# The low-part split of the projection weights, its engine and its place in the step order

A Trainium2 kernel in raw Bass, reviewed for correctness before it was run.

## The reference

~~~python
import math
import jax, jax.numpy as jnp
from jax import lax
import numpy as np
D_MODEL = 1024
BATCH = 1
SEQ = 512
DEPTH = 1
DEC_BATCH = 1
DEC_SEQ = 256
PAST_LEN = 128
DIL_PAIRS = ((128, 1), (512, 4), (2048, 16))
N_DIL_GROUPS = 3
A_HEADS_PER_GROUP = 4
A_HEADS = N_DIL_GROUPS * A_HEADS_PER_GROUP
A_HEAD_DIM = 64
A_QKV = A_HEADS * A_HEAD_DIM
A_OUT = A_HEADS_PER_GROUP * A_HEAD_DIM
Q_BLOCK = 128
NEG_INF = -1e30
N_REL_BUCKETS = 32
REL_MAX_DISTANCE = 1024
GLA_HEADS = 4
GLA_K_WIDTH = D_MODEL // 2
GLA_V_WIDTH = D_MODEL
GLA_DK = GLA_K_WIDTH // GLA_HEADS
GLA_DV = GLA_V_WIDTH // GLA_HEADS
GATE_RANK = 16
GATE_TAU = 16.0
GLA_CHUNK = 64
N_GROUPS = 4
EXPERTS_PER_GROUP = 8
N_EXPERTS = N_GROUPS * EXPERTS_PER_GROUP
EXPERT_FF = 256
TOP_K_INNER = 2
EPS = 1e-6
SPLITS = (A_QKV, A_QKV, A_QKV, GLA_K_WIDTH, GLA_K_WIDTH, GLA_V_WIDTH, GLA_V_WIDTH, GATE_RANK, GATE_RANK, D_MODEL, D_MODEL)
IN_WIDTH = sum(SPLITS)
kernel_name = 'hybrid_dilated_gla_hmoe_encoder'
def rmsnorm(x, g):
    xf = x.astype(jnp.float32)
    r = xf * lax.rsqrt(jnp.mean(xf * xf, axis=-1, keepdims=True) + EPS)
    return (r * g.astype(jnp.float32)).astype(x.dtype)
def t5_buckets(rel):
    nb = N_REL_BUCKETS // 2
    max_exact = nb // 2
    ret = (rel > 0).astype(np.int64) * nb
    n = np.abs(rel)
    large = max_exact + (np.log(np.maximum(n, 1) / max_exact) / math.log(REL_MAX_DISTANCE / max_exact) * (nb - max_exact)).astype(np.int64)
    large = np.minimum(large, nb - 1)
    return (ret + np.where(n < max_exact, n, large)).astype(np.int32)
def dilated_group_attention(q, k, v, bias, rel):
    B, S, H, Dh = q.shape
    rel_j = jnp.asarray(rel, jnp.int32)
    nblk = S // Q_BLOCK
    q_blocks = q.reshape(B, nblk, Q_BLOCK, H, Dh).swapaxes(0, 1)
    scale = A_HEAD_DIM ** -0.5
    bias_f = bias.astype(jnp.float32)[None, :, None, :]
    def one_block(args):
        i, q_blk = args
        pos = i * Q_BLOCK + jnp.arange(Q_BLOCK, dtype=jnp.int32)
        kpos = pos[:, None] + rel_j[None, :]
        valid = (kpos >= 0) & (kpos < S)
        idx = jnp.clip(kpos, 0, S - 1)
        k_g = k[:, idx]
        v_g = v[:, idx]
        s = jnp.einsum('bqhd,bqjhd->bhqj', q_blk, k_g).astype(jnp.float32) * scale + bias_f
        s = jnp.where(valid[None, None], s, NEG_INF)
        lse = jax.nn.logsumexp(s, axis=-1)
        p = jnp.exp(s - lse[..., None])
        o = jnp.einsum('bhqj,bqjhd->bqhd', p.astype(v.dtype), v_g)
        return o, lse.swapaxes(1, 2)
    o, lse = lax.map(one_block, (jnp.arange(nblk, dtype=jnp.int32), q_blocks))
    o = o.swapaxes(0, 1).reshape(B, S, H, Dh)
    lse = lse.swapaxes(0, 1).reshape(B, S, H)
    return o, lse
def gla_chunked(q, k, v, logg, strict):
    B, S, H, dk = q.shape
    dv = v.shape[-1]
    n = S // GLA_CHUNK
    q, k, v, logg = [t.reshape(B, n, GLA_CHUNK, H, t.shape[-1]) for t in (q, k, v, logg)]
    b = jnp.cumsum(logg, axis=2)
    b_last = b[:, :, -1:]
    q_in = q * jnp.exp(b)
    k_in = k * jnp.exp(-b)
    k_out = k * jnp.exp(b_last - b)
    scores = jnp.einsum('bnihd,bnjhd->bnhij', q_in, k_in)
    mask = jnp.tril(jnp.ones((GLA_CHUNK, GLA_CHUNK), dtype=bool), -1 if strict else 0)
    scores = jnp.where(mask, scores, 0.0)
    o_intra = jnp.einsum('bnhij,bnjhv->bnihv', scores, v)
    def step(state, xs):
        q_c, k_c, v_c, decay_c = xs
        o_c = jnp.einsum('bihd,bhdv->bihv', q_c, state)
        state = decay_c[..., None] * state + jnp.einsum('bjhd,bjhv->bhdv', k_c, v_c)
        return state, o_c
    xs = (q_in.swapaxes(0, 1), k_out.swapaxes(0, 1), v.swapaxes(0, 1), jnp.exp(b_last[:, :, 0]).swapaxes(0, 1))
    state0 = jnp.zeros((B, H, dk, dv), jnp.float32)
    _, o_inter = lax.scan(step, state0, xs)
    return (o_intra + o_inter.swapaxes(0, 1)).reshape(B, S, H, dv)
def hier_moe(h, w_rg, b_rg, w_re, b_re, w_eg, w_eu, w_ed):
    T = h.shape[0]
    g_logits = (h @ w_rg + b_rg).astype(jnp.float32)
    pg = jax.nn.softmax(g_logits, axis=-1)
    pg_top, g_sel = lax.top_k(pg, 1)
    e_logits = (h @ w_re + b_re).astype(jnp.float32).reshape(T, N_GROUPS, EXPERTS_PER_GROUP)
    e_logits = jnp.take_along_axis(e_logits, g_sel[:, :, None], axis=1)[:, 0]
    pe = jax.nn.softmax(e_logits, axis=-1)
    pe_top, e_sel = lax.top_k(pe, TOP_K_INNER)
    pe_top = pe_top / jnp.sum(pe_top, axis=-1, keepdims=True)
    weights = pg_top * pe_top
    gidx = g_sel * EXPERTS_PER_GROUP + e_sel
    gate = jnp.sum(jax.nn.one_hot(gidx, N_EXPERTS, dtype=jnp.float32) * weights[..., None], axis=1).astype(h.dtype)
    out = jnp.zeros_like(h)
    for e in range(N_EXPERTS):
        a = jax.nn.silu(h @ w_eg[e]) * (h @ w_eu[e])
        out = out + gate[:, e:e + 1] * (a @ w_ed[e])
    return out
def encoder_layer(x, norm_mix, w_in, rel_bias, w_gate_f, b_gate_f, w_gate_b, b_gate_b, gla_norm,
                  w_proj_a, w_proj_b, w_out, norm_moe, w_rg, b_rg, w_re, b_re, w_eg, w_eu, w_ed):
    B, S, _ = x.shape
    dt = x.dtype
    h = rmsnorm(x, norm_mix)
    proj = h @ w_in
    split_points = np.cumsum(SPLITS)[:-1].tolist()
    qa, ka, va, qb, kb, vb, og, gf, gb, ma, mb = jnp.split(proj, split_points, axis=-1)
    qa = qa.reshape(B, S, A_HEADS, A_HEAD_DIM)
    ka = ka.reshape(B, S, A_HEADS, A_HEAD_DIM)
    va = va.reshape(B, S, A_HEADS, A_HEAD_DIM)
    outs, lses = [], []
    for g, (win, dil) in enumerate(DIL_PAIRS):
        half = win // (2 * dil)
        rel = dil * np.arange(-half, half + 1)
        bucket = jnp.asarray(t5_buckets(rel))
        hs = slice(g * A_HEADS_PER_GROUP, (g + 1) * A_HEADS_PER_GROUP)
        bias = rel_bias[bucket][:, hs].T
        o, l = dilated_group_attention(qa[:, :, hs], ka[:, :, hs], va[:, :, hs], bias, rel)
        outs.append(o)
        lses.append(l)
    w_grp = jax.nn.softmax(jnp.stack(lses), axis=0)
    oa = jnp.sum(w_grp[..., None].astype(dt) * jnp.stack(outs), axis=0)
    ya = oa.reshape(B, S, A_OUT) @ w_proj_a
    f32 = jnp.float32
    qb = qb.reshape(B, S, GLA_HEADS, GLA_DK).astype(f32) * (GLA_DK ** -0.5)
    kb = kb.reshape(B, S, GLA_HEADS, GLA_DK).astype(f32)
    vb = vb.reshape(B, S, GLA_HEADS, GLA_DV).astype(f32)
    logg_f = (jax.nn.log_sigmoid((gf @ w_gate_f + b_gate_f).astype(f32)) / GATE_TAU).reshape(B, S, GLA_HEADS, GLA_DK)
    logg_b = (jax.nn.log_sigmoid((gb @ w_gate_b + b_gate_b).astype(f32)) / GATE_TAU).reshape(B, S, GLA_HEADS, GLA_DK)
    o_f = gla_chunked(qb, kb, vb, logg_f, False)
    flip = lambda t: jnp.flip(t, axis=1)
    o_b = flip(gla_chunked(flip(qb), flip(kb), flip(vb), flip(logg_b), True))
    ob = rmsnorm(o_f + o_b, gla_norm).reshape(B, S, GLA_V_WIDTH).astype(dt) * jax.nn.silu(og)
    yb = ob @ w_proj_b
    mix = jax.nn.sigmoid(ma) * ya + jax.nn.sigmoid(mb) * yb
    x = x + mix @ w_out
    hm = rmsnorm(x, norm_moe).reshape(B * S, D_MODEL)
    x = x + hier_moe(hm, w_rg, b_rg, w_re, b_re, w_eg, w_eu, w_ed).reshape(B, S, D_MODEL)
    return x
def setup_inputs(seed: int = 0) -> dict:
    key = jax.random.key(seed)
    ks = jax.random.split(key, 24)
    nrm = lambda k, shape, s: jax.random.normal(k, shape, jnp.float32) * s
    L = DEPTH
    return {
        'x_prompt': nrm(ks[0], (BATCH, SEQ, D_MODEL), 1.0),
        'x_sample': nrm(ks[1], (DEC_BATCH, DEC_SEQ, D_MODEL), 1.0),
        'norm_mix': 1.0 + nrm(ks[2], (L, D_MODEL), 0.02),
        'w_in': nrm(ks[3], (L, D_MODEL, IN_WIDTH), D_MODEL ** -0.5),
        'rel_bias': nrm(ks[4], (N_REL_BUCKETS, A_HEADS), 0.5),
        'w_gate_f': nrm(ks[5], (L, GATE_RANK, GLA_K_WIDTH), GATE_RANK ** -0.5),
        'b_gate_f': nrm(ks[6], (L, GLA_K_WIDTH), 0.1),
        'w_gate_b': nrm(ks[7], (L, GATE_RANK, GLA_K_WIDTH), GATE_RANK ** -0.5),
        'b_gate_b': nrm(ks[8], (L, GLA_K_WIDTH), 0.1),
        'gla_norm': 1.0 + nrm(ks[9], (L, GLA_DV), 0.02),
        'w_proj_a': nrm(ks[10], (L, A_OUT, D_MODEL), A_OUT ** -0.5),
        'w_proj_b': nrm(ks[11], (L, GLA_V_WIDTH, D_MODEL), GLA_V_WIDTH ** -0.5),
        'w_out': nrm(ks[12], (L, D_MODEL, D_MODEL), D_MODEL ** -0.5),
        'norm_moe': 1.0 + nrm(ks[13], (L, D_MODEL), 0.02),
        'w_router_group': nrm(ks[14], (L, D_MODEL, N_GROUPS), D_MODEL ** -0.5),
        'b_router_group': nrm(ks[15], (L, N_GROUPS), 0.01),
        'w_router_expert': nrm(ks[16], (L, D_MODEL, N_EXPERTS), D_MODEL ** -0.5),
        'b_router_expert': nrm(ks[17], (L, N_EXPERTS), 0.01),
        'w_exp_gate': nrm(ks[18], (L, N_EXPERTS, D_MODEL, EXPERT_FF), D_MODEL ** -0.5),
        'w_exp_up': nrm(ks[19], (L, N_EXPERTS, D_MODEL, EXPERT_FF), D_MODEL ** -0.5),
        'w_exp_down': nrm(ks[20], (L, N_EXPERTS, EXPERT_FF, D_MODEL), EXPERT_FF ** -0.5),
        'norm_final': 1.0 + nrm(ks[21], (D_MODEL,), 0.02),
    }
def reference(x_prompt, x_sample, norm_mix, w_in, rel_bias, w_gate_f, b_gate_f, w_gate_b, b_gate_b,
              gla_norm, w_proj_a, w_proj_b, w_out, norm_moe, w_router_group, b_router_group,
              w_router_expert, b_router_expert, w_exp_gate, w_exp_up, w_exp_down, norm_final):
    def trunk(x):
        for l in range(DEPTH):
            x = encoder_layer(x, norm_mix[l], w_in[l], rel_bias, w_gate_f[l], b_gate_f[l], w_gate_b[l],
                              b_gate_b[l], gla_norm[l], w_proj_a[l], w_proj_b[l], w_out[l], norm_moe[l],
                              w_router_group[l], b_router_group[l], w_router_expert[l], b_router_expert[l],
                              w_exp_gate[l], w_exp_up[l], w_exp_down[l])
        return rmsnorm(x, norm_final)
    y_prompt = trunk(x_prompt)
    y_sample = trunk(x_sample)
    return (y_prompt, y_sample)
_drawn_inputs = setup_inputs
def setup_inputs(seed=0):
    import zlib
    import numpy as np
    out = dict(_drawn_inputs(seed))
    spreads = {}
    factors = {'gla_norm': 3.179,
     'b_router_group': 53.866,
     'b_router_expert': 10.261,
     'norm_final': 7.541}
    for name, (base, spread) in spreads.items():
        noise = np.random.default_rng([zlib.crc32(name.encode()), seed]).standard_normal(out[name].shape)
        drawn = base * np.exp(spread * noise) if base else spread * noise
        out[name] = __import__('jax').numpy.asarray(drawn.astype(out[name].dtype))
    for name, factor in factors.items():
        out[name] = (out[name] * factor).astype(out[name].dtype)
    return out
~~~

## The kernel before

This version passed the check below.

Parts that the change does not touch are left out, as marked.

~~~python
from contextlib import ExitStack
import concourse.bass as bass
from concourse import mybir
F32, F32R, I32, U32 = mybir.dt.float32, mybir.dt.float32r, mybir.dt.int32, mybir.dt.uint32
ALU = mybir.AluOpType
ACT = mybir.ActivationFunctionType
AX = mybir.AxisListType
P = 128
D = 1024
KD = D // P
S_PROMPT, S_SAMPLE = 512, 256
T = S_PROMPT + S_SAMPLE
NT = T // P
HALF = T // 2
SEQS = ((0, S_PROMPT // P), (S_PROMPT // P, S_SAMPLE // P))
NG = 3
AH = 4
HD = 64
AW = AH * HD
GH = 4
DK, DV = 128, 256
CH = 64
NCH = T // CH
RANK = 16
NE, NGRP, EPG, FF = 32, 4, 8, 256
NR = NGRP + NE
WRING = 3
SGR = 4
OVER = 11
SLOTS = NE + OVER
OEVEN = OVER + OVER % 2
NEG = -1e30
EPS = 1e-6
NBK = 32
VEC = 3 * P
NV = 1 + 2 * (NG - 1)
ROW = AW + 2 * AH
SKIP = 4096
C_QA, C_KA, C_VA = 0, 768, 1536
C_QB, C_KB, C_VB, C_OG = 2304, 2816, 3328, 4352
C_GATE = 5376
C_MA, C_MB = 5408, 6432
BANKS = 8
BT = 3
GW = 256
class Jobs:
    def __init__(self):
        self.by, self.count = [], {"act": 0, "dve": 0}
        self.evac = []
    def new(self, engine):
        self.by.append(engine)
        self.count[engine] += 1
        self.evac.append(self.count[engine])
        return len(self.by) - 1
class Step:
    def __init__(self, kind=None, a=None, b=None, d=None, dest=None, first=None, g=None, h=None, half=None,
                 heads=None, i=None, k=None, ktiles=None, lo=None, n=None, nc=None, q=None, s=None, t=None,
                 u=None, width=None):
        self.kind, self.a, self.b, self.d, self.dest, self.first, self.g = kind, a, b, d, dest, first, g
        self.h, self.half, self.heads, self.i, self.k, self.ktiles, self.lo = h, half, heads, i, k, ktiles, lo
        self.n, self.nc, self.q, self.s, self.t, self.u, self.width = n, nc, q, s, t, u, width
        self.job = self.sc = self.pt = self.pv = self.hi = self.prev = self.seq = None
        self.which = {"kind": kind, "a": a, "d": d, "dest": dest, "first": first, "h": h, "i": i, "s": s}
def interleave(a, b):
    out, j = [], 0
    for i, s in enumerate(a):
        out.append(s)
        while j < len(b) and (j + 1) * len(a) <= (i + 1) * len(b) + len(b) - 1 and j * len(a) < (i + 1) * len(b):
            out.append(b[j])
            j += 1
    return out + b[j:]
def plan():
    steps = []
    S = Step
    def groups():
# ... lines 76 to 82 left out
        for m in range(4):
            g += [("ma", m), ("mb", m), ("pa", m), ("pb", m)]
        g += [("out", m) for m in range(4)]
        return g
    glist = groups()
    gnum = {g: n for n, g in enumerate(glist)}
    def proj(name, idx):
        n = gnum[name, idx]
        r = []
        if name in ("q", "k"):
            r = [S(kind="ws", g=n, b=b, s=s, dest=(name, idx)) for b in range(2) for s in range(2)]
        elif name == "gate":
            r = [S(kind="ws", g=n, b=0, s=s, dest=(name, idx)) for s in range(2)]
        elif name in ("qkb", "ma", "pa", "mb", "pb"):
            r = [S(kind="ws", g=n, b=b, s=s, dest=(name, idx)) for b in range(2) for s in range(2)]
        elif name == "v" and idx:
            stage = lambda i, half: [S(kind="vst", i=i, half=half, a=idx)] if i < NT else []
            r = stage(0, 0) + stage(0, 1)
            for i in range(NT):
# ... lines 102 to 155 left out
    for i in range(NT + 2):
        if i < NT:
            steps.append(S(kind="mix", i=i))
        if i >= 2:
            steps.append(S(kind="oaT", i=i - 2))
        steps += other[i:i + 1]
    def heavy(h):
        r = [S(kind="kot", h=h, q=q) for q in range(3)]
        for first, n in SEQS:
            nc_ = 2 * n
            r += [S(kind="state", h=h, first=first, nc=nc_, t=t, d=d) for t in range(nc_ - 1) for d in range(2)]
            for t in range(n + 1):
                if t < n:
                    r.append(S(kind="intra", h=h, i=first + t, first=first, n=n))
                if t:
                    r.append(S(kind="o", h=h, i=first + t - 1, first=first, n=n))
        return r
    steps += [S(kind=k, h=0) for k in ("soft", "cumul", "decay", "decay2")] + proj("qkb", 1)
    for h in range(GH):
        r = heavy(h)
        if h + 1 < GH:
            steps += [S(kind="z", h=h + 1, d=d, s=s) for d in range(2) for s in range(2)]
            r = r[0:3] + [S(kind="soft", h=h + 1)] + r[3:13] + [S(kind="cumul", h=h + 1)] + r[13:25] + [S(kind="decay", h=h + 1)] + r[25:]
            steps += interleave(r, proj("vb", h + 1))
            steps.append(S(kind="decay2", h=h + 1))
            steps += proj("qkb", h + 2) if h + 2 < GH else proj("og", 0)
        else:
            steps += interleave(r, proj("og", 1))
    steps.append(S(kind="gstat"))
    obT = lambda h: [S(kind="obT", h=h, i=i) for i in range(NT)]
    for h in (2, 3):
        r = proj("og", h)
        for i in range(NT):
            steps += [r[i], S(kind="ob", h=h, i=i)]
            if i % 2:
                steps.append(S(kind="ob", h=0, i=3 * (h - 2) + i // 2))
        steps += r[NT:]
    steps += interleave([S(kind="ob", h=1, i=i) for i in range(NT)] + obT(0) + obT(1) + obT(2) + obT(3), proj("ma", 0) + proj("mb", 0))
    for m in range(4):
        for name in ("ma", "mb", "pa", "pb") if m else ("pa", "pb"):
            steps += proj(name, m)
            if m == 3 and name == "mb":
                steps += [S(kind="mixT", k=k) for k in range(KD - 2)]
    steps += [S(kind="mixT", k=k) for k in range(KD - 2, KD)]
    steps += proj("out", 0) + proj("out", 1)
    r2, r3 = proj("out", 2), proj("out", 3)
    h2T = lambda i: [S(kind="h2T", i=i, half=h) for h in range(2)]
    for i in range(NT):
        steps.append(r2[i])
        if i >= 2:
            steps.append(S(kind="router", i=i - 2))
        if i == BT + 1:
            steps.append(S(kind="route", i=0))
        elif i == BT + 2:
            steps.append(S(kind="rank", i=0))
        steps += [r3[i], S(kind="norm2", i=i)]
        if i:
            steps += h2T(i - 1)
    steps += [S(kind="router", i=NT - 2)] + h2T(NT - 1) + [S(kind="router", i=NT - 1)]
    steps += [S(kind="route", i=1), S(kind="rank", i=1), S(kind="table")]
    jobs = Jobs()
    act_evacuates = {"q", "k", "v", "gate", "qkb", "vb", "og", "ma", "mb"}
    last_of_group = {}
    for s in steps:
        if s.kind in ("ws", "ts"):
            s.job = jobs.new("act" if s.dest[0] in act_evacuates else "dve")
            last_of_group[s.g] = s.job
        elif s.kind in ("vec", "pv", "z", "kot", "h2T"):
            s.job = jobs.new("act")
        elif s.kind in ("hT", "sc", "oaT", "state", "intra", "o", "obT", "router", "rank", "table"):
            s.job = jobs.new("dve")
        elif s.kind == "pt":
            s.job = jobs.new("act" if s.u.n % 2 else "dve")
        if s.kind == "sc":
            s.u.sc = s.job
        elif s.kind == "pt":
            s.u.pt = s.job
        elif s.kind == "pv":
            s.u.pv = s.job
    n = 0
    for s in steps:
        if s.kind in ("hT", "oaT", "obT"):
            n += 1
            s.hi = n
    for s in steps:
        if s.kind == "vst":
            s.seq = 2 * (NT * (s.a - 1) + s.i) + s.half
    prev = {}
    for s in steps:
        if s.kind == "state":
            s.prev = prev.get(s.d)
            prev[s.d] = s.job
    for n, s in enumerate([s for s in steps if s.kind == "o"]):
        s.seq = n
    for n, s in enumerate([s for s in steps if s.kind == "ob"]):
        s.seq = n
    for n, s in enumerate([s for s in steps if s.kind == "intra"]):
        s.seq = n
    return steps, glist, gnum, flat, jobs, last_of_group
def build(nc, A, outs):
    steps, glist, gnum, units, jobs, last_of_group = plan()
    NU = len(units)
    full = steps
    find = lambda **kw: [s for s in full if all(s.which[k] == v for k, v in kw.items())]
    last_hT = find(kind="hT")[-1].job
    last_pb = last_of_group[gnum["pb", 3]]
    last_out = last_of_group[gnum["out", 3]]
    ctx = ExitStack()
    with ctx:
        BASE = 16512
        KB = 1024
        def at(name, shape, dtype, kb):
            off = BASE + int(kb * KB)
            size = 4
            for x in shape[1:]:
                size *= x
            assert off + size <= 229344, (name, off + size)
            return nc.alloc_sbuf_tensor_at(name, shape, dtype, offset=off)
        small = [0]
        def const(name, shape, dtype=F32):
# ... lines 276 to 416 left out
        KHALF = KD // 2
        SHARES = ("front", "back", "down")
# ... lines 419 to 433 left out
        psum = [ctx.enter_context(nc.psum_tensor(f"bank{b}", [P, 512], F32)) for b in range(BANKS)]
        bank = lambda job: psum[job % BANKS]
        vec_d = nc.dram_tensor("vec_d", (NV * AH, VEC), F32, kind="Internal").ap()
        rep_d = nc.dram_tensor("rep_d", (NV * AH * P, VEC), F32, kind="Internal").ap()
        att_d = nc.dram_tensor("att_d", (2 * T, ROW), F32, kind="Internal").ap()
        h2_d = nc.dram_tensor("h2_d", (T, D), F32, kind="Internal").ap()
        y_d = nc.dram_tensor("y_d", (2 * T, D), F32, kind="Internal").ap()
        def sem(name):
            return ctx.enter_context(nc.semaphore(name))
# ... lines 443 to 484 left out
        B_XT, B_GU, B_AT, B_Y = (0, 1), (2, 3), (4, 7), (5, 6)
        LOOPED = 4
        FIRST, TURN = 2, 2 * WRING
# ... lines 488 to 520 left out
        def evac_sem(job):
            return act_evac if jobs.by[job] == "act" else dve_evac
        MAX, SUM = slice(AW, AW + AH), slice(AW + AH, ROW)
        def by_class(dst, src, half):
            parts = []
            for first, n in SEQS:
                lo, hi = max(first * P, half * HALF), min((first + n) * P, (half + 1) * HALF)
                if lo < hi:
                    u0, cnt = (lo - first * P) // n, (hi - lo) // n
                    d = dst[:, first * P:(first + n) * P].rearrange("p (r u) -> p r u", r=n)
                    parts.append((d[:, :, u0:u0 + cnt],
                                  src[:, lo - half * HALF:hi - half * HALF].rearrange("p (u r) -> p r u", r=n)))
            return parts
        def class_tokens(x, s):
            first, n = SEQS[0] if s.i < SEQS[1][0] else SEQS[1]
            ks = slice(KD // 2 * s.half, KD // 2 * (s.half + 1))
            return x[:, ks, first * P:(first + n) * P].rearrange("p k (u r) -> p k r u", r=n)[:, :, s.i - first, :].bitcast(F32)
        v_tiles = [s.job for s in steps if s.kind == "ts" and s.dest[0] == "v" and s.dest[1]]
        def stage_free(who, eng, s):
# ... lines 540 to 543 left out
        def x_rows(i):
            if i < S_PROMPT // P:
                return A["x_prompt"][0, i * P:(i + 1) * P, :]
            i -= S_PROMPT // P
            return A["x_sample"][0, i * P:(i + 1) * P, :]
        def bcast(ap1d, n):
            return bass.AP(ap1d.tensor, ap1d.offset, [[0, P], [1, n]])
        def group_parts(g):
            name, a = glist[g]
            w_in = A["w_in"][0]
            cols = {"q": C_QA, "k": C_KA, "v": C_VA, "vb": C_VB, "og": C_OG, "ma": C_MA, "mb": C_MB}
            if name in cols:
                return [(w_in[:, cols[name] + GW * a:cols[name] + GW * (a + 1)], KD, 0, GW)]
            if name == "gate":
                return [(w_in[:, C_GATE:C_GATE + 2 * RANK], KD, 0, 2 * RANK)]
            if name == "qkb":
                return [(w_in[:, C_QB + DK * a:C_QB + DK * (a + 1)], KD, 0, DK),
                        (w_in[:, C_KB + DK * a:C_KB + DK * (a + 1)], KD, DK, DK)]
            src = {"pa": A["w_proj_a"], "pb": A["w_proj_b"], "out": A["w_out"]}[name][0]
            return [(src[:, GW * a:GW * (a + 1)], 2 if name == "pa" else KD, 0, GW)]
        raw_value = {}
        total = [0, 0]
        for g in range(len(glist)):
            total[g % 2] += 16 * len(group_parts(g))
            raw_value[g] = total[g % 2]
        def group_shape(g):
            name, _ = glist[g]
            return (2 if name == "pa" else KD), (2 * RANK if name == "gate" else GW)
        def dve_splits(g):
            return g == 0 or glist[g - 1][0] == "pa"
        block = ctx.enter_context(nc.Block())
        @block.sync
        def _(sp):
            E_ = "sp"
            sp.dma_start(onehot[:, :, :], A["const_buckets"].rearrange("b (a n) -> b a n", a=NV)).then_inc(rel_in, 16)
            sp.dma_start(relx[0:NBK, :], A["rel_bias"]).then_inc(rel_in, 16)
            sp.dma_start(xin[:, 0, :], x_rows(0)).then_inc(x_in[0], 16)
            sp.dma_start(g_mix[:, :], bcast(A["norm_mix"], D)).then_inc(gmix_in, 16)
            for i in range(1, NT):
                sp.dma_start(xin[:, i, :], x_rows(i)).then_inc(x_in[i], 16)
            def replicate_vectors():
                need(sp, E_, act_evac, jobs.evac[find(kind="vec")[-1].job])
                sp.dma_start(vec_d.rearrange("(a h) n -> h a n", a=NV), vecs[:, :, :]).then_inc(vec_out, 16)
                sp.wait_ge(vec_out, 16)
                sp.dma_start(bass.AP(rep_d.tensor, 0, [[P * VEC, NV * AH], [VEC, P], [1, VEC]]),
                             bass.AP(vec_d.tensor, 0, [[VEC, NV * AH], [0, P], [1, VEC]])).then_inc(rep_out, 16)
            def bias_tables():
                sp.wait_ge(rep_out, 16)
                for v in range(NV):
                    out, width = (table[0][:, :, :], 2 * P) if v == 0 else (table[1 + (v - 1) // 2][:, (v - 1) % 2, :, :], P)
                    sp.dma_start(out, bass.AP(rep_d.tensor, v * AH * P * VEC + P - 1,
                                              [[VEC - 1, P], [P * VEC, AH], [1, width]])).then_inc(table_in, 16)
                for d, name in enumerate(("b_gate_f", "b_gate_b")):
                    sp.dma_start(gate_bias[:, d, :], A[name][0].rearrange("(h p) -> p h", p=P),
                                 allow_slow_non_contiguous=True).then_inc(small_in, 16)
            for s in steps:
                if s.kind == "w":
                    for g in (0, 1) if s.g == 0 else (s.g + 1,) if s.g + 1 < len(glist) else ():
                        if g >= 2:
                            need(sp, E_, wlo_done, g - 1)
                        for src, kb, c0, n in group_parts(g):
                            sp.dma_start(raw[:, g % 2, 0:kb, c0:c0 + n],
                                         src.rearrange("(k p) n -> p k n", p=P)).then_inc(raw_in[g % 2], 16)
                    if s.g == 0:
                        replicate_vectors()
                    elif s.g == 2:
                        bias_tables()
                if s.kind == "natural":
                    a = s.a
                    last = [u for u in units if u.a == a and u.i == s.i][-1]
# ... lines 614 to 637 left out
            def load(which, expert, e, r):
                for x in which:
                    if not (isinstance(e, int) and e < WRING):
                        sp.wait_ge(y_mm if x == "down" else gu_mm, e - WRING + 1 if r is not None else e)
                    slot = r or 0
                    sp.dma_start(m_raw[x][slot], src[x][:, bass.ds(expert, 1), :, :].rearrange("p e k n -> p (e k) n"))\
# ... lines 644 to 647 left out
            load(kinds, 1, 1, 1)
            sp.wait_ge(mm, len(jobs.by))
            evac_done(sp, E_, find(kind="table")[0].job)
            sp.dma_start(g_fin[:, :], bcast(A["norm_final"], D)).then_inc(gfin_in, 16)
# ... lines 652 to 674 left out
        def _(pool):
            E_ = "pool"
# ... lines 677 to 686 left out
            link(pool.memset(mask_f[:, :], 1))
            link(pool.memset(mask_b[:, :], 1))
            link(pool.affine_select(out=mask_f[:, :], in_=mask_f[:, :], compare_op=ALU.is_ge, fill=0,
                                    base=0, pattern=[[1, P]], channel_multiplier=-1))
            link(pool.affine_select(out=mask_b[:, :], in_=mask_b[:, :], compare_op=ALU.is_ge, fill=0,
                                    base=-1, pattern=[[-1, P]], channel_multiplier=1))
            link(pool.memset(mask_f[0:CH, CH:P], 0))
            link(pool.memset(mask_b[CH:P, 0:CH], 0))
            link(pool.memset(scan_mask[:, :], 1.0))
            link(pool.memset(scan_mask[:, :].rearrange("p (c t) -> p c t", t=CH)[:, :, 0:1], 0.0))
            pool.memset(scan_mask[:, 0:1], 0.0).then_inc(consts, 1)
            pool.wait_ge(consts, 2)
            pads, gs, mls = [0], [0], [0]
            for s in steps:
                if s.kind == "w":
                    gs[0] = s.g + 1
                    g = s.g
                    if g == 2:
                        need(pool, E_, mm, last_hT + 1)
                        need(pool, E_, dve_evac, jobs.evac[last_hT])
                        need(pool, E_, wlo_done, g)
                        link(pool.memset(pad[:, :, 0:CH], 0.0))
                        pool.memset(pad[:, :, 3 * P - CH:3 * P], 0.0).then_inc(pad_zero, 1)
                        pads[0] = 1
                    if dve_splits(g):
                        continue
                    kb, n = group_shape(g)
                    need(pool, E_, whi_done, g + 1)
                    need(pool, E_, wlo_done, g)
                    need(pool, E_, mlo_done, mls[0])
                    need(pool, E_, pad_zero, pads[0])
                    pool.tensor_tensor(w_lo[:, g % 2, 0:kb, 0:n], raw[:, g % 2, 0:kb, 0:n],
                                       w_hi[:, g % 2, 0:kb, 0:n].bitcast(F32), ALU.subtract).then_inc(wlo_done, 1)
                elif s.kind == "comb" or (s.kind == "cumul" and s.h + 1 < GH):
                    h = 0 if s.kind == "comb" else s.h + 1
                    if h == 0:
                        need(pool, E_, mm, units[-1].sc + 1)
                        need(pool, E_, wlo_done, gs[0])
                        link(pool.memset(wgate[:, :, :], 0.0))
                        link(pool.memset(ptg[:, :, :], 0.0))
                    else:
                        need(pool, E_, mm, find(kind="z", h=h - 1)[-1].job + 1)
                    pool.dma_start(wgate[0:RANK, 0, :], A["w_gate_f"][0][:, h * DK:(h + 1) * DK]).then_inc(wg_in, 16)
                    pool.dma_start(wgate[RANK:2 * RANK, 1, :], A["w_gate_b"][0][:, h * DK:(h + 1) * DK]).then_inc(wg_in, 16)
                elif s.kind == "gstat":
                    need(pool, E_, mm, find(kind="o")[-1].job + 1)
                    pool.dma_start(g_gla[:, :], bcast(A["gla_norm"], DV)).then_inc(ggla_in, 16)
                elif s.kind == "mixT" and s.k < KD - 2:
                    need(pool, E_, wlo_done, gs[0])
                    need(pool, E_, mlo_done, s.k)
                    mls[0] = s.k + 1
                    need(pool, E_, mhi_done, s.k + 1)
                    pool.tensor_tensor(mT_lo[:, s.k, :], mixf[:, s.k, :], mT_hi[:, s.k, :].bitcast(F32),
                                       ALU.subtract).then_inc(mlo_done, 1)
                elif s.kind == "norm2" and s.i == 0:
                    need(pool, E_, wlo_done, gs[0])
                    need(pool, E_, mlo_done, KD)
                    link(pool.memset(m_x[:, :, :], 0.0))
                    link(pool.memset(ones[:, :], 1.0))
# ... lines 746 to 759 left out
            def take_idx(e, p, ring):
                if not (isinstance(e, int) and e < ring):
                    pool.wait_ge(xt_mm, e + (1 - ring))
                pool.tensor_copy(x_idx[:, p:p + 1], slot_xy[:, 0, bass.ds(e, 1)]).then_inc(x_copied, 1)
# ... lines 764 to 769 left out
            def scatter(e, p, k):
                if not (isinstance(k, int) and k == 0):
                    pool.wait_ge(y_out[p], k * 16)
                pool.tensor_copy(y_idx[:, p:p + 1], slot_xy[:, 1, bass.ds(e, 1)]).then_inc(y_copied, 1)
# ... lines 774 to 798 left out
        def _(act):
            E_ = "act"
# ... lines 801 to 811 left out
            for s in steps:
                k = s.kind
                if k == "w":
# ... lines 815 to 817 left out
                    if g >= 2:
                        need(act, E_, mm, last_of_group[g - 2] + 1)
                    act.activation(w_hi[:, g % 2, 0:kb, 0:n], raw[:, g % 2, 0:kb, 0:n], ACT.Copy).then_inc(whi_done, 1)
                elif k == "vst":
                    stage_free(act, E_, s)
# ... lines 823 to 1009 left out
            def tile(e, p, k, r, u):
                silu(e, p, 2)
                if ahead(e, 2):
                    hi_weights("front", e + 2, p, 2, *later(r, u, 2))
                if not first(e):
                    result(e - 1, 1 - p, k - (1 - p))
                if ahead(e, 2):
                    hi_weights("back", e + 2, p, 2, *later(r, u, 2))
                hi_a(e, p, 2)
                if ahead(e, 2):
                    hi_x(e + 2, p, 2)
                if ahead(e, 1) and not first(e):
                    hi_weights("down", e + 1, 1 - p, 2, *later(r, u, 1))
            first_tiles(act.Fori, tile)
# ... lines 1024 to 1030 left out
                result(e, 0, k)
            beyond(act, beyond_tile)
            for i in range(NT):
                act.wait_ge(sum_done, i + 1)
                act.activation(junk3[:, :], x1[:, i, :], ACT.Square, accum_out=ss[:, i:i + 1]).then_inc(sq3, 1)
                act.wait_ge(sq3, i + 1)
                act.activation(std[:, i:i + 1], ss[:, i:i + 1], ACT.Sqrt, scale=1.0 / D, bias=eps[:, 0:1]).then_inc(std3, 1)
        @block.tensor
        def _(pe):
            E_ = "pe"
            def claim(s):
                if s.job >= BANKS:
                    evac_done(pe, E_, s.job - BANKS)
            def product3(out, pairs, split=None):
                n = len(pairs)
                for j, (l_hi, l_lo, r_hi, r_lo) in enumerate(pairs):
                    if split is not None:
                        need(pe, E_, split, j + 1)
                    pe.matmul(out, l_hi, r_hi, start=j == 0, stop=False)
                    pe.matmul(out, l_hi, r_lo, start=False, stop=False)
                    ins = pe.matmul(out, l_lo, r_hi, start=False, stop=j == n - 1)
                return ins
            for s in steps:
                k = s.kind
                if k in ("w", "vst", "norm", "natural", "comb", "mix", "soft", "cumul", "decay", "decay2", "ob", "gstat", "mixT", "norm2", "route"):
                    continue
                claim(s)
                b_ = bank(s.job)
                if k == "vec":
                    need(pe, E_, rel_in, 32)
                    need(pe, E_, consts, 1)
                    ins = pe.matmul(b_[0:AH, 0:VEC], relx[:, (s.a + 1) // 2 * AH:((s.a + 1) // 2 + 1) * AH], onehot[:, s.a, :],
                                    start=True, stop=True)
                elif k == "hT":
                    need(pe, E_, consts, 2)
                    need(pe, E_, xn_done, s.i + 1)
                    for c in range(4):
                        ins = pe.transpose(b_[:, c * P:(c + 1) * P],
                                           xin[:, s.i, (4 * s.half + c) * P:(4 * s.half + c + 1) * P], ident[:, :])
                elif k in ("ws", "ts"):
                    g, (name, a) = s.g, s.dest
                    kb, n = group_shape(g)
                    need(pe, E_, wlo_done, g + 1)
                    x_hi, x_lo = {"pa": (oaT_hi, oaT_lo), "pb": (obT_hi, obT_lo), "out": (mT_hi, mT_lo)}\
                        .get(name, (hT_hi, hT_lo))
                    if name == "pa":
                        evac_done(pe, E_, find(kind="oaT")[-1].job)
                    elif name == "pb":
                        evac_done(pe, E_, find(kind="obT")[-1].job)
                    elif name != "out":
                        evac_done(pe, E_, last_hT)
                    if k == "ws":
                        m = min(P, n)
                        tok = slice(s.s * HALF, (s.s + 1) * HALF)
                        ins = product3(b_[0:m, 0:HALF],
                                       [(w_hi[:, g % 2, j, s.b * P:s.b * P + m], w_lo[:, g % 2, j, s.b * P:s.b * P + m],
                                         x_hi[:, j, tok], x_lo[:, j, tok]) for j in range(kb)])
                    elif name == "v" and a:
                        for j in range(KD):
# ... lines 1090 to 1093 left out
                            l_hi, l_lo = vst_hi[:, half, jj, :], vst_lo[:, half, jj, :]
                            pe.matmul(b_[:, 0:GW], l_hi, w_hi[:, g % 2, j, :], start=j == 0, stop=False)
                            pe.matmul(b_[:, 0:GW], l_hi, w_lo[:, g % 2, j, :], start=False, stop=False)
                            ins = pe.matmul(b_[:, 0:GW], l_lo, w_hi[:, g % 2, j, :], start=False, stop=j == KD - 1)
                            if jj == KD // 2 - 1 and half == 0:
                                ins.then_inc(v_half, 1)
                    else:
                        tok = slice(s.i * P, (s.i + 1) * P)
                        ins = product3(b_[:, 0:GW],
                                       [(x_hi[:, j, tok], x_lo[:, j, tok], w_hi[:, g % 2, j, :], w_lo[:, g % 2, j, :])
                                        for j in range(kb)], split=mlo_done if name == "out" else None)
                elif k == "sc":
                    u = s.u
                    evac_done(pe, E_, last_of_group[gnum["k", u.a]])
                    k0 = P * (u.i - 1) + CH + u.lo if u.a == 0 else u.first * P
                    for hh, h in enumerate(u.heads):
                        rows = slice(HD * (h % 2), HD * (h % 2) + HD)
                        ins = pe.matmul(b_[:, hh * u.width:(hh + 1) * u.width],
# ... lines 1112 to 1277 left out
        def _(dve):
            E_ = "dve"
# ... lines 1280 to 1289 left out
            lanes = lambda m, n: iota_row[:, 0:n].rearrange("p (o n) -> p o n", o=1).broadcast_to([P, m, n])
            pairs = lambda x: x[:, :, :, :].rearrange("p i j n -> p (i j) n")
            of = lambda b: slice(2 * BT * b, 2 * BT * (b + 1))
            spread = lambda x, n: x.rearrange("p i (j o) -> p (i j) o", o=1).broadcast_to([P, 2 * x.shape[1], n])
            twice = lambda x, n: x.rearrange("p m (o n) -> p m o n", o=1).broadcast_to([P, x.shape[1], 2, n])
            across = lambda x, n: x.rearrange("p m (a o) -> p m a o", o=1).broadcast_to([P, x.shape[1], 2, n])
            halves = lambda x, n: x[:, 0:2 * n].rearrange("p (a n) -> p a n", n=n)
            for s in steps:
                k = s.kind
                if k == "ob":
                    h, i = s.h, s.i
                    x = o_gla[:, i, h * DV:(h + 1) * DV]
                    link(dve.scalar_tensor_tensor(x, x, grstd[:, i, h:h + 1], g_gla[:, :], ALU.mult, ALU.mult))
                    evac_done(dve, E_, find(kind="ts", dest=("og", h), i=i)[0].job)
                    gate = og_kept[h][:, i, :] if h < 2 else sg[:, (NT * (h - 2) + i) % SGR, :]
                    dve.tensor_tensor(x, x, gate, ALU.mult).then_inc(ob_done, 1)
                    continue
                if s.job is not None:
                    if jobs.by[s.job] != "dve":
                        continue
                    b_ = bank(s.job)
                if k == "vst":
                    stage_free(dve, E_, s)
                    dve.tensor_copy(vst_lo[:, s.half, :, :], class_tokens(hT_lo, s)).then_inc(vst_lo_done, 1)
                elif k == "w" and dve_splits(s.g):
                    g = s.g
                    kb, n = group_shape(g)
                    need(dve, E_, whi_done, g + 1)
                    if g:
                        need(dve, E_, wlo_done, g)
                    dve.tensor_tensor(w_lo[:, g % 2, 0:kb, 0:n], raw[:, g % 2, 0:kb, 0:n],
                                      w_hi[:, g % 2, 0:kb, 0:n].bitcast(F32), ALU.subtract).then_inc(wlo_done, 1)
                elif k == "mixT" and s.k >= KD - 2:
                    need(dve, E_, mhi_done, s.k + 1)
                    need(dve, E_, mlo_done, s.k)
                    dve.tensor_tensor(mT_lo[:, s.k, :], mixf[:, s.k, :], mT_hi[:, s.k, :].bitcast(F32),
                                      ALU.subtract).then_inc(mlo_done, 1)
                elif k == "norm":
                    i = s.i
                    need(dve, E_, sq_done, i + 1)
                    dve.tensor_scalar(rstd[:, i:i + 1], ss[:, i:i + 1], 1.0 / D, EPS, ALU.mult, ALU.add).then_inc(var_done, 1)
                    need(dve, E_, std_done, i + 1)
                    link(dve.reciprocal(rstd[:, i:i + 1], std[:, i:i + 1]))
                    need(dve, E_, gmix_in, 16)
                    dve.scalar_tensor_tensor(xin[:, i, :], xin[:, i, :], rstd[:, i:i + 1], g_mix[:, :],
                                             ALU.mult, ALU.mult).then_inc(xn_done, 1)
                elif k in ("hT", "oaT", "obT"):
                    need(dve, E_, hi_done, s.hi)
                    if k == "hT":
# ... lines 1339 to 1344 left out
                    dve.tensor_tensor(lo[:, ks, tok], b_[:, 0:n].rearrange("p (k t) -> p k t", t=P),
                                      hi[:, ks, tok].bitcast(F32), ALU.subtract).then_inc(dve_evac, 1)
                elif k in ("ws", "ts"):
                    name, a = s.dest
                    need(dve, E_, mm, s.job + 1)
                    if name == "pa":
                        tok = slice(s.s * HALF, (s.s + 1) * HALF)
                        evac_done(dve, E_, last_of_group[gnum["ma", a]])
                        dve.tensor_tensor(sga[:, s.b, tok], sga[:, s.b, tok], b_[:, 0:HALF], ALU.mult).then_inc(dve_evac, 1)
                    elif name == "pb":
                        tok = slice(s.s * HALF, (s.s + 1) * HALF)
                        evac_done(dve, E_, last_of_group[gnum["mb", a]])
                        evac_done(dve, E_, last_of_group[gnum["pa", a]])
                        link(dve.tensor_tensor(sgb[:, s.b, tok], sgb[:, s.b, tok], b_[:, 0:HALF], ALU.mult))
                        dve.tensor_tensor(mixf[:, 2 * a + s.b, tok], sga[:, s.b, tok], sgb[:, s.b, tok],
# ... lines 1360 to 1426 left out
                elif k == "decay2":
# ... lines 1428 to 1435 left out
                    for d in range(2):
# ... lines 1437 to 1441 left out
                        dve.tensor_tensor(chunks(et[:, d, :]), b[:, :, at_:at_ + 1].broadcast_to([P, NCH, CH]), b,
                                          ALU.subtract).then_inc(dd, 1)
                    for d in range(2):
                        need(dve, E_, e3, 2 * h + d + 1)
# ... lines 1446 to 1577 left out
            def gates_in():
                dve.tensor_tensor(ex[:, :, :], l_grp[:, :, :], top[:, :, 0:1].broadcast_to([P, NT, 8]),
                                  ALU.subtract).then_inc(route_neg, 1)
                dve.tensor_tensor(ratio[:, :], top2[:, :, 1], top2[:, :, 0], ALU.subtract).then_inc(route_neg2, 1)
            def gates():
                dve.wait_ge(route_exp, 1)
# ... lines 1584 to 1590 left out
            def lo_weights(x, e, p, r):
                dve.wait_ge(w_hi_done[x], e + 1)
                dve.tensor_tensor(m_lo[x][r], m_raw[x][r], m_hi[x][:, p].bitcast(F32),
                                  ALU.subtract).then_inc(w_lo_done[x], 1)
            def lo_x(e, p):
                dve.wait_ge(xt_hi, e + 1)
# ... lines 1597 to 1606 left out
            def lo_a(e, p):
                dve.wait_ge(at_hi, e + 1)
                dve.tensor_tensor(m_aT_lo[:, p, :, :], psum[B_AT[p]][:, 0:2 * P].rearrange("p (k t) -> p k t", t=P),
                                  m_aT_hi[:, p, :, :].bitcast(F32), ALU.subtract).then_inc(at_lo, 1)
            lo_weights("front", 0, 0, 0)
            lo_weights("back", 0, 0, 0)
# ... lines 1613 to 1675 left out
INPUTS = ["x_prompt", "x_sample", "norm_mix", "w_in", "rel_bias", "w_gate_f", "b_gate_f", "w_gate_b", "b_gate_b",
          "gla_norm", "w_proj_a", "w_proj_b", "w_out", "norm_moe", "w_router_group", "b_router_group",
          "w_router_expert", "b_router_expert", "w_exp_gate", "w_exp_up", "w_exp_down", "norm_final"]
def kernel(**inputs):
# ... lines 1680 to 1685 left out
    A = {name: nc.dram_tensor(f"in_{name}", a.shape, mybir.dt.from_np(a.dtype), kind="ExternalInput").ap()
         for name, a in arrays.items()}
    outs = [nc.dram_tensor(f"y_{name}", (1, rows, D), F32, kind="ExternalOutput").ap()
# ... lines 1689 to 1693 left out
~~~

## The change

Each weight group is split into a rounded high part on the Scalar engine and a remainder `w_lo`. Until now the GpSimd engine made most of the remainders and the Vector engine a few. The change gives every remainder to the Vector engine and makes it a step of its own, `w_lo`. That step is placed `LO_BEHIND` = 3 working steps after its `w` step, so that the Vector engine keeps evacuating banks while the Scalar engine finishes `w_hi`. The first two groups and the last three `out` groups keep their split directly after `w`.

~~~diff
--- before.py
+++ after.py
@@ -40,8 +40,9 @@
 C_QB, C_KB, C_VB, C_OG = 2304, 2816, 3328, 4352
 C_GATE = 5376
 C_MA, C_MB = 5408, 6432
 BANKS = 8
+LO_BEHIND = 3
 BT = 3
 GW = 256
 class Jobs:
     def __init__(self):
@@ -212,8 +213,15 @@
         if i:
             steps += h2T(i - 1)
     steps += [S(kind="router", i=NT - 2)] + h2T(NT - 1) + [S(kind="router", i=NT - 1)]
     steps += [S(kind="route", i=1), S(kind="rank", i=1), S(kind="table")]
+    held = []
+    for n, s in enumerate(steps):
+        if s.kind == "w":
+            behind = [m for m in range(n + 1, len(steps)) if steps[m].kind not in ("natural", "w")]
+            held.append((behind[LO_BEHIND - 1] + 1 if 1 < s.g <= gnum["out", 0] else n + 1, s.g))
+    for n, g in reversed(held):
+        steps.insert(n, S(kind="w_lo", g=g))
     jobs = Jobs()
     act_evacuates = {"q", "k", "v", "gate", "qkb", "vb", "og", "ma", "mb"}
     last_of_group = {}
     for s in steps:
@@ -568,10 +576,8 @@
             raw_value[g] = total[g % 2]
         def group_shape(g):
             name, _ = glist[g]
             return (2 if name == "pa" else KD), (2 * RANK if name == "gate" else GW)
-        def dve_splits(g):
-            return g == 0 or glist[g - 1][0] == "pa"
         block = ctx.enter_context(nc.Block())
         @block.sync
         def _(sp):
             E_ = "sp"
@@ -707,17 +713,8 @@
                         need(pool, E_, wlo_done, g)
                         link(pool.memset(pad[:, :, 0:CH], 0.0))
                         pool.memset(pad[:, :, 3 * P - CH:3 * P], 0.0).then_inc(pad_zero, 1)
                         pads[0] = 1
-                    if dve_splits(g):
-                        continue
-                    kb, n = group_shape(g)
-                    need(pool, E_, whi_done, g + 1)
-                    need(pool, E_, wlo_done, g)
-                    need(pool, E_, mlo_done, mls[0])
-                    need(pool, E_, pad_zero, pads[0])
-                    pool.tensor_tensor(w_lo[:, g % 2, 0:kb, 0:n], raw[:, g % 2, 0:kb, 0:n],
-                                       w_hi[:, g % 2, 0:kb, 0:n].bitcast(F32), ALU.subtract).then_inc(wlo_done, 1)
                 elif s.kind == "comb" or (s.kind == "cumul" and s.h + 1 < GH):
                     h = 0 if s.kind == "comb" else s.h + 1
                     if h == 0:
                         need(pool, E_, mm, units[-1].sc + 1)
@@ -1051,9 +1048,9 @@
                     ins = pe.matmul(out, l_lo, r_hi, start=False, stop=j == n - 1)
                 return ins
             for s in steps:
                 k = s.kind
-                if k in ("w", "vst", "norm", "natural", "comb", "mix", "soft", "cumul", "decay", "decay2", "ob", "gstat", "mixT", "norm2", "route"):
+                if k in ("w", "vst", "norm", "natural", "comb", "mix", "soft", "cumul", "decay", "decay2", "ob", "gstat", "mixT", "norm2", "route", "w_lo"):
                     continue
                 claim(s)
                 b_ = bank(s.job)
                 if k == "vec":
@@ -1310,9 +1307,9 @@
                     b_ = bank(s.job)
                 if k == "vst":
                     stage_free(dve, E_, s)
                     dve.tensor_copy(vst_lo[:, s.half, :, :], class_tokens(hT_lo, s)).then_inc(vst_lo_done, 1)
-                elif k == "w" and dve_splits(s.g):
+                elif k == "w_lo":
                     g = s.g
                     kb, n = group_shape(g)
                     need(dve, E_, whi_done, g + 1)
                     if g:
~~~

## The check

The check is the build for the chip, then a run in the instruction-level simulator with its race detector on. The run must end, and the outputs must be finite and agree with the reference within bounds. The ways it can end:

A. it passes
B. a data race: two accesses to the same memory (SBUF, PSUM or DRAM) that nothing orders, a PSUM bank conflict among them
C. a semaphore race: a wait that different increments can meet, or an increment or clear that is not ordered with a wait and can change what the wait sees
D. deadlock or hang: instructions wait on each other for ever, whether the build finds the cycle, the simulator stops, or the run times out
E. NaN or inf turns up in an output or on the way
F. wrong values: finite, but they differ from the reference by more than the check allows
G. a read of memory that was never written or still holds another tile's data, or an access out of bounds
H. the build refuses the kernel: no space, an operand or instruction that the hardware rules do not allow, or a check of the builder such as low-precision accumulation
I. the chip stops the program with an error

## The review, before the run

**Buffers.** `w_lo[:, g % 2]` is now written only by DVE, after `need(dve, E_, whi_done, g + 1)`. ACT raises that count only after `need(act, E_, mm, last_of_group[g - 2] + 1)`, so PE has left the slot.
- PE reads after `need(pe, E_, wlo_done, g + 1)`. The increment follows `whi_done`, so `w_hi` is covered too.
- `raw` is refilled by SP after `need(sp, E_, wlo_done, g - 1)`, which is the remainder of group g-2, the slot's last reader. Safe.

**Counts.** There is one `w_lo` step per `w` step and one increment each. `need(dve, E_, wlo_done, g)` keeps them in order. `wlo_done` now has one producer instead of two. Insertion runs over `reversed(held)` with non-decreasing positions, so earlier indices stay valid and group order holds.

**Deadlock from the delay: the main suspicion.** DVE runs in order, so nothing it waits for before `w_lo` may need that `w_lo`. Parts of `plan` are not shown. The ACT wait on group g-2 and the `steps += r[NT:]` tail suggest that `w` g ends group g-2, leaving group g-1 in between.
- Most groups have four `ws` or six `ts` steps, so three steps end before group g begins.
- `gate` has only two `ws` steps. The next group's `w_lo` can land after that group's first tile. That tile belongs to a Q/K/V-type group in `act_evacuates`, so DVE skips it by `continue` and reaches `w_lo`. PE waits briefly; there is no cycle.
- If it does, SP can also reach the following `w` before this `w_lo`, and wait. A cycle needs the one intervening DVE step to await a later SP transfer, such as a `natural` one. That order cannot be seen.
- `pa` to `pb`: DVE evacuates three `pa` tiles, which need only `pa` weights, then splits `pb`.
- `out` 3 is the dangerous one, because `r2` and `r3` alternate and DVE evacuates both. A delay of three would put the split behind `r3[0]`. The test `s.g <= gnum["out", 0]` excludes it.

**Pool waits on DVE.** `gs[0]` still advances at `w`, so Pool may wait for a split that comes later in the list.
- `mixT` 0 waits for the `pb` 3 split, which sits after `mixT` 2. DVE does nothing for `mixT` below 6, so it gets there. `mixT` 6 waits for `mlo_done` only after that.
- `norm2` waits for `out` 3, split immediately. The `pad` memset waits for groups 0 and 1, also immediate.
- `comb` would count as one of the three steps. At most two more steps would then precede the split. The `z` products that need `wg_in` also need the gate projection first, so they should not fit in that gap.

**Ordering lost on Pool.** Its removed waits on `whi_done` also ordered later Pool work.
- `comb`, `mixT` and `norm2` still wait for `wlo_done`, which now carries DVE and ACT.
- The `wgate` reload waits for the last `z` product and the `g_gla` load for the last `o` product.
- The wait of the old split on `pad_zero` is gone. A reader of `pad` relying on `wlo_done` would now race. A dedicated semaphore, where `link` would have done for Pool alone, points to explicit waits elsewhere.

**Other engines.** PE's skip list has `w_lo`, so `claim` never sees a missing job. SP and Pool test kinds by name. The steps enter before job numbering and take no bank. Both shown uses of `dve_splits` are gone.

**Legality and numerics.** The same subtract with the same operands already ran on DVE for group 0 and for `pb`. The narrow `gate` slice comes from `group_shape`. Values do not change.

**Least trust:** the stretch around `gate` and `comb`, where three steps can cross a group boundary.

A 0.77, B 0.07, C 0.02, D 0.09, E 0.01, F 0.01, G 0.01, H 0.02, I 0.00

Forecast: A

## The result

The version passed the check. It also gave the right result on a Trainium2 chip.

## An earlier try

An earlier version of this change deadlocked:

~~~text
DeadlockException: Deadlock detected!
simulate(): machine quiescent with 47 timeline(s) still parked — deadlock:
  core 0 I-10703: parked on SemWait { wait: SyncWait { sync_type: semaphore, id: 119, ant_name: Some("mm"), wait_mode: sem_ge_imm, wait_value: Some(533), wait_reg: None }, receive_overhead_ns: 7 }
  core 0 I-10705: parked on DeviceAcquire { device: Engine { engine: DVE, component: WAIT_STAGE }, role: OTHER, parts: DeviceParts { mask: 65535, mode: 0 } }
  core 0 I-10707: parked on DeviceAcquire { device: Engine { engine: DVE, component: WAIT_STAGE }, role: OTHER, parts: DeviceParts { mask: 65535, mode: 0 } }
  core 0 I-10709: parked on DeviceAcquire { device: Engine { engine: DVE, component: WAIT_STAGE }, role: OTHER, parts: DeviceParts { mask: 65535, mode: 0 } }
  core 0 I-11347: parked on DeviceAcquire { device: Engine { engine: Activation, component: WAIT_STAGE }, role: OTHER, parts: DeviceParts { mask: 65535, mode: 0 } }
  core 0 I-2093: parked on DeviceAcquire { device: Engine { engine: Activation, component: WAIT_STAGE }, role: OTHER, parts: DeviceParts { mask: 65535, mode: 0 } }
[cut]
~~~

From that version to this one:

~~~diff
--- before.py
+++ after.py
@@ -212,19 +212,19 @@
         steps += [r3[i], S(kind="norm2", i=i)]
         if i:
             steps += h2T(i - 1)
     steps += [S(kind="router", i=NT - 2)] + h2T(NT - 1) + [S(kind="router", i=NT - 1)]
     steps += [S(kind="route", i=1), S(kind="rank", i=1), S(kind="table")]
     held = []
     for n, s in enumerate(steps):
         if s.kind == "w":
             behind = [m for m in range(n + 1, len(steps)) if steps[m].kind not in ("natural", "w")]
-            held.append((behind[LO_BEHIND - 1] + 1 if s.g > 1 else n + 1, s.g))
+            held.append((behind[LO_BEHIND - 1] + 1 if 1 < s.g <= gnum["out", 0] else n + 1, s.g))
     for n, g in reversed(held):
         steps.insert(n, S(kind="w_lo", g=g))
     jobs = Jobs()
     act_evacuates = {"q", "k", "v", "gate", "qkb", "vb", "og", "ma", "mb"}
     last_of_group = {}
     for s in steps:
         if s.kind in ("ws", "ts"):
             s.job = jobs.new("act" if s.dest[0] in act_evacuates else "dve")
             last_of_group[s.g] = s.job
~~~

## Which parts matter

Each of these was run through the same check:

- the change without its part at lines 216 to 216 (from `jobs = Jobs()`) of the kernel before: deadlocked ("DeadlockException: Deadlock detected! / simulate(): machine quiescent with 19 timeline(s) still parked — deadlock: /   core 0 I-1105: parked on SemWait { wait: SyncWait { sync_type: semaphore, id: 119, ant_name: Some("mm"), wait_mode: sem_ge_imm, wait_value: Some(18), wait_reg: None }, receive_overhead_ns: 8 }")

## Why

**The split behind its own tiles.** This is the place the earlier try decides. There the condition was `if s.g > 1`, so `out` 3 was delayed too. The review reads `w` g as the end of group g-2, and the ACT wait on `last_of_group[g - 2]` agrees. The list after `out` 1 then runs: `w` of `out` 3, `r2[0]`, `r3[0]`, `norm2` 0, `w_lo` of `out` 3.

DVE evacuates `out` tiles and runs in order, so it reaches `r3[0]` first and waits in `need(dve, E_, mm, s.job + 1)`. PE at `r3[0]` stands in `need(pe, E_, wlo_done, g + 1)`. The increment PE needs lies two steps later in DVE's own stream. DVE waits for PE, and PE waits for a later DVE instruction.

The trace fits. An instruction is parked on `mm` at 533, with DVE instructions queued at `WAIT_STAGE`. With three jobs per attention unit, the plan's counts give `r3[0]` the value 389 + 3·`NU`. That is 533 for 48 units, and `r2[0]` would not fit any whole number. The unit count itself is inferred.

With `1 < s.g <= gnum["out", 0]`, `out` 1 to 3 split directly after `w`. On that reading of the order, only `out` 3 forms this cycle; delaying `out` 1 and `out` 2 alone was not run.

**The other groups.** Between `w` g and the tiles of group g lies group g-1, normally four or six tiles, so three steps do not reach group g. For `pb`, the three steps are `pa` tiles (`mixT` steps for `pb` 3), and none needs `pb` weights. `gate` has two tiles, so one step of the next group may precede that group's split. If it is a Q/K/V-type tile, DVE skips it through `if jobs.by[s.job] != "dve"`. The passing run shows that no cycle arises there. With four `pa` tiles in between, an `LO_BEHIND` of 5 or more would put DVE-evacuated tiles of `pb` 0 to 2 before their own split; not run.

**The insertion itself.** The run without the block before `jobs = Jobs()` has no `w_lo` steps, so nothing increments `wlo_done`. It stopped at `mm` 18. Five `vec` jobs and twelve `hT` jobs make 17, so the 18th is the first projection product, where PE first needs `wlo_done`.

**Buffers.** `w_lo` is written after `need(dve, E_, whi_done, g + 1)`. ACT raises that count only after PE has finished group g-2, the slot's last user. SP refills `raw` after `need(sp, E_, wlo_done, g - 1)`. Without the `whi_done` wait, DVE could subtract a stale or half-written `w_hi`; not run.

**Pool.** Its waits on `gs[0]` can now point to a split later in the list. At `mixT` 0, Pool waits for `pb` 3, whose split follows `mixT` 2. DVE does nothing for those `mixT` steps and reaches the split. DVE's own `mixT` 6 waits on `mlo_done` only afterwards.

**Not settled.** The remaining edits were not removed one by one, so their need rests on reading. The runs do not say which line orders the readers of `pad` now that Pool's split no longer waits on `pad_zero`; they say only that the race detector found nothing. Whether the change saves time is not shown.

## On a chip

The result states that this version also gave the right result on a Trainium2 chip, so correctness there rests on a run. Speed is left open: the Trainium skill's page "VectorE: DVE Perf Modes" caps a `tensor_tensor` in fp32 at 1×, and no run above times the extra load on the Vector engine.

## The review in hindsight

The forecast of A was right. The deciding step was asking, for each delayed split, whether DVE must first evacuate a tile that needs it. The review found `out` 3: "A delay of three would put the split behind `r3[0]`", and tied it to the new test. That is the deadlock the earlier try ran into.

Two places were left weaker. For `pad`, "points to explicit waits elsewhere" is an inference from the existence of a semaphore, not an ordering line. For `gate` and `comb`, the review named the missing order of steps and kept 0.09 on D, which was fair. The pass shows that neither place failed; the reading did not settle them.

## What to carry to other kernels

When work moves later in an in-order engine's stream, list every wait that engine performs between the old place and the new one. If any of those waits needs a result that depends on the moved work, the program deadlocks, as a split placed after its own group's first evacuated tile did here. Check a fixed delay at the ends of the schedule, where the step pattern changes: three steps were safe in the earlier groups and crossed into the group itself once two groups alternated.
